# A change to a kernel

A Trainium2 kernel in raw Bass. Each change is traced through the code before it is run; then its result is given, and at the end why.

## The inputs

From the reference program:

~~~python
D_MODEL = 1024
BATCH = 1
SEQ = 256
DEPTH = 2
N_EVEN = (DEPTH + 1) // 2
N_ODD = DEPTH // 2
HEAD_DIM = 64
ATT_HEADS = D_MODEL // (2 * HEAD_DIM)
ATT_WIDTH = ATT_HEADS * HEAD_DIM
ROPE_DIM = HEAD_DIM // 4
ROPE_THETA = 500000.0
DILATED_BRANCHES = ((128, 1), (512, 4), (2048, 16))
ATT_BLOCK = 128
NEG_INF = -1e30
SSM_WIDTH = D_MODEL - ATT_WIDTH
SSM_GROUP = 16
SSM_GROUPS = SSM_WIDTH // SSM_GROUP
SSM_STATE = 64
EVEN_IN = 3 * ATT_WIDTH + SSM_WIDTH
LRU_WIDTH = D_MODEL
LRU_BLOCKS = 4
LRU_BLOCK_DIM = LRU_WIDTH // LRU_BLOCKS
CONV_WIDTH = 4
RG_C = 8.0
FFN_HIDDEN = -(-8 * D_MODEL // (3 * 256)) * 256
NORM_EPS = 1e-6
GRID_W = 64
ROPE_THETA_2 = 10000.0
Q_BLOCK = 128
EPS = 1e-6
N_MIXERS = 2
N_MEM = 256
MEM_HEADS = 4
MEM_HEAD_DIM = 128
MEM_W = MEM_HEADS * MEM_HEAD_DIM
MLA_HEADS = 8
MLA_Q_RANK = 384
MLA_KV_RANK = 256
MLA_NOPE = 128
MLA_ROPE = 64
MLA_V = 128
MLA_IN_W = MLA_Q_RANK + MLA_KV_RANK + MLA_ROPE
GQA_HEADS = 8
GQA_KV_HEADS = 2
GQA_HEAD_DIM = 128
def setup_inputs(seed=0):
    out = dict(first_inputs(seed))
    for name, value in second_inputs(seed + 1).items():
        if name != "x":
            out[name + "_2"] = value
    return out
def setup_inputs(seed=0):
    import zlib
    import numpy as np
    out = dict(_drawn_inputs(seed))
    spreads = {}
    factors = {'s5_a_re': 8.0,
     'rg_conv_b': 2.902,
     'rg_b_r': 8.0,
     'rg_b_i': 8.0,
     'mem_norm_2': 8.0,
     'norm_mix_2': 6.133,
     'memq_norm_2': 8.0,
     'memk_norm_2': 8.0,
     'mla_q_a_norm_2': 8.0,
     'mla_kv_a_norm_2': 8.0,
     'mla_q_norm_2': 8.0,
     'mla_k_norm_2': 8.0,
     'gqa_q_norm_2': 8.0,
     'gqa_k_norm_2': 8.0}
    for name, (base, spread) in spreads.items():
        noise = np.random.default_rng([zlib.crc32(name.encode()), seed]).standard_normal(out[name].shape)
        drawn = base * np.exp(spread * noise) if base else spread * noise
        out[name] = __import__('jax').numpy.asarray(drawn.astype(out[name].dtype))
    for name, factor in factors.items():
        out[name] = (out[name] * factor).astype(out[name].dtype)
    return out
~~~

## The kernel

This version passes the check below. Parts that the changes do not touch are left out, as marked.

~~~python
import numpy as np
import concourse.bass as bass
from concourse import mybir
from collections import namedtuple
from contextlib import ExitStack
F = 2816
CH = 2048
NR = 3
NW = 3
EV_OUT = (0, 2, 4, 6)
OUT0 = (0, 2, 8, 10, 4, 6)
def cut(name, lead, k0, nk, cols):
# ... lines 13 to 77 left out
        at = 0
# ... lines 79 to 109 left out
        elif name in ("s5_a_re", "s5_a_im"):
# ... lines 111 to 135 left out
    col = np.tile(np.arange(64, dtype=np.float32), 4)
    ax = dim // 2
    inv = (np.float32(10000.0) ** (-np.arange(0, ax, 2, dtype=np.float32) / np.float32(ax))).astype(np.float32)
    cs, sn = [], []
    for pos in (row, col):
        ang = (pos[:, None] * inv).astype(np.float32)
# ... lines 142 to 145 left out
def tables():
# ... lines 147 to 150 left out
    bias = np.where(c > 0, np.log(np.maximum(c, 1)), -1e30)
    two = lambda a: a.reshape(2, 128, 256).transpose(1, 0, 2).reshape(128, 512)
    inv = (np.float32(500000.0) ** (-(np.arange(8, dtype=np.float32) * np.float32(2.0) / np.float32(16)))).astype(np.float32)
# ... lines 154 to 158 left out
def numbered(names):
    return {n: i + 1 for i, n in enumerate(names.split())}
# ... lines 161 to 169 left out
    def up(self):
        self.n += 1
        return 1
SIGNALS = """w0 w1 w2 hi lo used
# ... lines 174 to 180 stand in the diff
Signals = namedtuple("Signals", SIGNALS)
NAMED_RSTD = """row0 p10 p11 row1 p20 p21 row2 mem0 memk0 p30 p31 row3 p40 p41 row4
    zq pe zk mem1 n0 nk0 zm qp memk1 n1 nk1 row5 row6 g0 g2 g1 g3 row7"""
RSTD = numbered(NAMED_RSTD)
# ... lines 185 to 188 left out
GT = counted(("memk0", 2), ("qt0", 2), ("kt0", 2), ("qmt", 2), ("qpt", 2), ("memk1", 2), ("qt1", 2), ("kt1", 2),
             ("g0", 2), ("g2", 1), ("g1", 2), ("g3", 2))
HSUM = numbered("memk0 n0 nk0 zm qp memk1 n1 nk1")
SO = dict(memk0=8, zq=20, zk=22, zm=26, pe=24, memk1=8, qp=42, n0=34, nk0=8, n1=34, nk1=8, g3=26, g2=20, g0=8, g1=34)
def program(nc, A, PLAN, NCH):
    f32, f32r, i32 = mybir.dt.float32, mybir.dt.float32r, mybir.dt.int32
    ALU, ACT, AX = mybir.AluOpType, mybir.ActivationFunctionType, mybir.AxisListType
    MUL, ADD, SUB = ALU.mult, ALU.add, ALU.subtract
    TWO_PI = 6.283185307179586
    MAGIC = 12582912.0
    C1, C2 = 6.28125, float(np.float32(0.0019350051879882812))
    C3 = TWO_PI - C1 - C2
    sc_mla, sc_mem = 192.0 ** -0.5, 128.0 ** -0.5
    top = ExitStack()
    with top:
        S = Signals(*[top.enter_context(nc.semaphore("s_" + n)) for n in SIGNALS.split()])
        scope = [top]
        def sb(name, shape, dt=f32):
            return scope[-1].enter_context(nc.sbuf_tensor(name, shape, dt))
        X = sb("X", [128, 2, 1024])
        HTh, HTl = sb("HTh", [128, 8, 256], f32r), sb("HTl", [128, 8, 256], f32r)
        with ExitStack() as sc:
# ... lines 211 to 213 left out
            CQ_, _ = sb("CQ", [128, 16, 32]), sb("YAlgap", [128, 512])
            RT = sb("RT", [128, 16, 128])
            scope.pop()
        YAh, YAl = sb("YAh", [128, 12, 256], f32r), sb("YAl", [128, 12, 256], f32r)
        RAW = sb("RAW", [128, NR, CH])
        WH, WL = sb("WH", [128, NW, CH], f32r), sb("WL", [128, NW, CH], f32r)
        BC = sb("BC", [128, 1024])
        ident = sb("ident", [128, 128])
        cst = sb("cst", [128, NCOL])
        st = sb("st", [128, 64])
        mh = sb("mh", [128, 16])
        YG = sb("YG", [128, 2, 1024])
        JK = sb("JK", [128, 1024])
        PS = top.enter_context(nc.psum_tensor("PS", [128, 8, 512], f32))
        def col(name, i=0, n=1):
            return cst[:, COL[name] + i:COL[name] + i + n]
# ... lines 230 to 237 left out
                out += [sb(key + n, [128, 2, 2, 256]) for n in ("TH", "SG", "AN")]
                scope.pop()
            return out
        FB = [None] * 4
        with ExitStack() as sc:
# ... lines 243 to 245 left out
            inv = sb("inv", [128, 8])
# ... lines 247 to 253 left out
            K0 = sb("K0", [128, 4, 32])
            pos = sb("pos", [128, 2], i32)
# ... lines 256 to 262 stand in the diff
            W = sb("W", [128, 4, 4, 128])
            WAT = (0, 3, 2, 1)
# ... lines 265 to 268 left out
            CC, AB = (YG[:, i, :].rearrange("p (r j c) -> p r j c", r=2, j=16) for i in range(2))
            hp = sb("hp", [128, 2])
# ... lines 271 to 285 left out
        with ExitStack() as sc:
# ... lines 287 to 292 left out
            KZ = sb("KZ", [128, 2, 512])
# ... lines 294 to 297 left out
        with ExitStack() as sc:
# ... lines 299 to 305 left out
            ZA, ZB, ZC, ZD = (sb(f"Z{i}", [128, 2, 512]) for i in range(4))
            RP, RQ = (BC[:, 512 * i:512 * i + 512].rearrange("p (h d) -> p h d", d=64) for i in range(2))
# ... lines 308 to 323 left out
            Y3 = sb("A3Y", [128, 2, 512])
            scope.pop()
# ... lines 326 to 335 stand in the diff
            return (YAh, YAl, 8 + k) if k < 4 else (MHh, MHl, k - 4)
        MEM_BANKS = ((0, 1, 6, 7), (4, 5, 6, 7))
        FFNS = ("ffn0", "ffn1", "ffn2", "ffn3")
        WHEN = (3, 5, 5, 5, 5, 3, 3, 3)
        FPAIRS = ((0, 1), (6, 7), (2, 3))
# ... lines 341 to 344 left out
        def turn_n(ed, t, j):
            return 4 * ed + 2 * t + j + 1
        def htlo_n(ed, t, k):
            return 16 * ed + 8 * t + k + 1
# ... lines 349 to 356 left out
        HEADS2 += [dict(parts=[(QMT[:, h, :], KM[0][:, h, :])], v=[VM[0][:, kt, 128 * h:128 * h + 128] for kt in range(2)],
                        banks=(4, 5), at=128 * h) for h in range(4)]
# ... lines 359 to 362 left out
        HEADS3 += [dict(parts=[(QMg[:, h, :], KM[1][:, h, :])], v=[VM[1][:, kt, 128 * h:128 * h + 128] for kt in range(2)],
                        banks=(6, 7), at=128 * h) for h in range(4)]
        def pe(e):
# ... lines 366 to 372 left out
            def product(c, out, src, k, t, w, start, stop):
                hi, lo = src
                ts = slice(128 * t, 128 * t + 128)
# ... lines 376 to 384 left out
            def turn(ed, t, halves=(0, 1)):
                for j in halves:
                    if ed:
                        e.wait_ge(S.x, x_n(ed, t, j))
                    for i in range(4):
# ... lines 390 to 423 stand in the diff
                    e.wait_ge(S.lo, c + 4)
                    last = min(k + per, nkt) - 1
                    while k <= last:
                        for t in range(2):
                            if before:
                                before(k, t)
                            w = slice(off + (k % per) * N, off + (k % per + 1) * N)
                            hi, lo, kk = src(k) if callable(src) else (*src, k)
# ... lines 432 to 439 left out
            def wide_mm(cs, ed, src_of, before, behind=None, free0=None):
# ... lines 441 to 445 left out
                def both(c, k, t, between=None):
                    hi, lo, j = src_of(k)
# ... lines 448 to 462 left out
                for t in range(2):
                    for i in range(4):
                        c = cs[n - 2 + i // 2]
                        if t == 0 and i % 2 == 0:
                            e.wait_ge(S.lo, c + 4)
                            before(n - 2 + i // 2)
                        tk = both(c, 2 * n - 4 + i, t, next_turn if t == 1 and i == 3 and ed < 8 else None)
                        if t == 0 and i == 3:
# ... lines 471 to 477 stand in the diff
                    b = 4 + g % 2
                    if g > 1:
                        e.wait_ge(S.ylo, fold_n(f, g - 2))
                    for t in range(2):
                        e.wait_ge(S.an, gt_n(f, g, t))
                        for j in range(2):
# ... lines 484 to 490 stand in the diff
                            e.wait_ge(S.an, gt_n(f, g - 3, t))
                    rows_mm(cs[2 * g:2 * g + 2], 4, 8, 512, (HTh, HTl), FPAIRS[g % 3], freed)
                    fold(g - 1)
                wide_mm(cs[22:], ed + 1, lambda k: ydst(f, k), lambda ci: e.wait_ge(S.ylo, fold_n(f, ci)), lambda: fold(10))
            def b_turn():
                e.wait_ge(S.pd, PD["AB_"])
                for ri in range(2):
                    for q in range(4):
                        tk = transp(PS[:, 6 + ri, 128 * q:128 * q + 128], AB[:, ri, 4 * q:4 * q + 4, :].rearrange("p j c -> p (j c)"))
                tk.then_inc(S.bet, 1)
            def direct_terms():
# ... lines 502 to 509 left out
            def b_u(q):
                if q:
                    e.wait_ge(S.bread, q)
                for half in range(2):
                    if half:
                        e.wait_ge(S.bhalf, q + 1)
                    for par, B in enumerate((BBe, BB)):
                        for ri in range(2):
                            for j in (2 * half, 2 * half + 1):
                                rows, o = slice(32 * j, 32 * j + 32), 256 * half + 128 * ri
                                tk = e.matmul(PS[:, 4 + j % 2, o:o + 128], B[rows, ri, q, :], uT[rows, q, par:256:2],
                                              start=half == 0 and par == 0 and ri == 0, stop=half == 1 and par == 1 and ri == 1)
                    tk.then_inc(S.bu if half else S.bhalf, 1)
# ... lines 523 to 541 left out
            def glu():
                c = PLAN["glu"][0]
                e.wait_ge(S.lo, c + 4)
                e.wait_ge(S.gl, 1)
                for k in range(4):
                    for m in range(4):
                        w = slice(512 * k + 128 * m, 512 * k + 128 * m + 128)
                        tk = mm3(PS[:, 4 + m // 2, 256 * (m % 2):256 * (m % 2) + 256], WH[:, c % NW, w], WL[:, c % NW, w],
                                 YAh[:, 8 + k, :], YAl[:, 8 + k, :], k == 0 and m % 2 == 0, k == 3 and m % 2 == 1)
                tk.then_inc(S.used, 1)
            def attention0():
# ... lines 553 to 583 left out
                def finish(g):
                    if g == 0:
                        e.wait_ge(S.ssm, 4)
                    else:
                        e.wait_ge(S.ol, 1)
                    four(7, Y0, 0, lambda j, t: e.wait_ge(S.yt, 2 * g + t + 1) if j == 0 else None).then_inc(S.ytp, 1)
# ... lines 590 to 592 left out
                for h in range(9):
# ... lines 594 to 597 left out
                    if h:
# ... lines 599 to 605 stand in the diff
                    if h > 1:
# ... lines 607 to 635 left out
                def finish(h0):
                    G = (base + h0) // 4
                    for jp in range(2):
                        four(heads[h0]["banks"][jp], Y, jp,
                             lambda j, t: e.wait_ge(S.yt, 2 * G + t + 1) if j == 0 and jp == 0 else None).then_inc(S.ytp, 1)
# ... lines 641 to 668 left out
            HT = (HTh, HTl)
# ... lines 670 to 679 stand in the diff
                e.wait_ge(S.bbe, 2)
                b_u(0)
            def q_ready(jp, t):
                if t == 0:
                    e.wait_ge(S.ev, 5 + jp)
# ... lines 685 to 689 left out
            def q_turn():
                pairs(Qn, (0, 1), q_ready)
            def k_turn():
                pairs(Kn, (0, 1), k_ready)
            def k_free(k, t):
                if k == 0:
                    e.wait_ge(S.ev, t + 1)
# ... lines 697 to 708 stand in the diff
                    e.wait_ge(S.ol, 1)
                elif ci == 1:
# ... lines 711 to 717 stand in the diff
                    if g == 2:
# ... lines 719 to 886 left out
        def act(e):
            n_split = [1]
            def split_hi(c, w=slice(0, CH)):
                e.activation(WH[:, c % NW, w], RAW[:, c % NR, w], ACT.Copy).then_inc(S.hi, 1)
            def feed(c, ed=0):
                while n_split[0] <= min(c + NW, NCH - 1):
                    n = n_split[0]
                    e.wait_ge((S.w0, S.w1, S.w2)[n % NR], 16 * ((n - 1) // NR + 1))
                    if n >= NW:
                        e.wait_ge(S.used, n - NW + 1)
                    if ed:
                        e.activation(WH[:, n % NW, 0:1024], RAW[:, n % NR, 0:1024], ACT.Copy).then_inc(S.hi2, 1)
                        split_hi(n, slice(1024, CH))
                    else:
                        split_hi(n)
                    n_split[0] = n + 1
# ... lines 903 to 906 left out
            def turn(ed, t, then=None):
                name, gi = GAINS[ed]
                ts = slice(128 * t, 128 * t + 128)
                for j in range(2):
                    e.wait_ge(S.turn, turn_n(ed, t, j))
                    for i in range(4):
                        k = 4 * j + i
                        tk = copy(HTh[:, k, ts], PS[:, 4 + 2 * t + j, 128 * i:128 * i + 128], col(name, gi + k))
                    tk.then_inc(S.hthi, 1)
                    if then:
                        then(j)
# ... lines 918 to 930 left out
            def edge_mm(cs, ed):
                turn(ed, 1)
                feed(cs[0] - 1)
                row_squares(ed)
                feed(cs[0])
            def rows_mm(cs, hook=None, last=True):
                for ci, c in enumerate(cs):
                    if last or ci < len(cs) - 1:
                        feed(c)
                    if hook:
                        hook(ci)
# ... lines 942 to 1002 left out
            def mem_hi(i):
                for j in range(4):
                    e.wait_ge(S.mt, 4 * i + j + 1)
                    for k in (2 * j, 2 * j + 1):
                        hi, _, kk = mem_tile(i, k)
# ... lines 1008 to 1020 left out
            e.dma_start(cst[:, :], A["cols"][:, :]).then_inc(S.c_c, 16)
            e.dma_start(pos[:, :], A["pos"][:, :]).then_inc(S.c_p, 16)
            e.dma_start(inv[:, :], A["tab"][:, 896:904]).then_inc(S.c_i, 16)
            e.wait_ge(S.fills, 1)
            copy(st[:, 62:64], mh[:, 0:2])
# ... lines 1026 to 1039 stand in the diff
                    e.wait_ge(S.c_t, 16)
                    e.wait_ge(S.pd, PD["PH"])
# ... lines 1042 to 1060 left out
            def gelu():
# ... lines 1062 to 1064 left out
                copy(YAh[:, 8:12, :], yq[:, :, :]).then_inc(S.gh, 1)
            def pairs(n, dst, banks, scale=1.0):
                for jp in range(2):
                    e.wait_ge(S.uq, 2 * n + jp + 1)
                    copy(dst[:, 2 * jp:2 * jp + 2, :], pair(banks[jp]), scale).then_inc(S.pairs, 1)
# ... lines 1070 to 1104 stand in the diff
            copy(K0[:, :, :], PS[:, 6, 0:128].rearrange("p (q o) -> p q o", q=4)).then_inc(S.k0, 1)
            e.wait_ge(S.uq, 2)
            evac_in("ev_q", (2, 3), Qn)
            feed(PLAN["ev_q"][1])
            angles(2)
            table(2)
            feed(PLAN["ev_k"][0])
            angles(3)
# ... lines 1113 to 1118 stand in the diff
            evac_in("ev_v", (2, 3), Vn)
            feed(PLAN["ev_v"][1])
            def attn_out(n, b, i0):
                e.wait_ge(S.ytp, n)
                copy(YAh[:, i0:i0 + 2, :], pair(b)).then_inc(S.oh, 1)
            def attention0():
                for h in range(10):
# ... lines 1126 to 1139 left out
                        copy(dst[:, 384:512], src[:, 384:512]).then_inc(S.pta, 1)
                    if h == 6:
# ... lines 1142 to 1148 stand in the diff
                e.activation(T0[:, :, :], PS[:, 4:6, :].rearrange("p a (b c) -> p (a b) c", b=2), ACT.Tanh, scale=0.5).then_inc(S.glua, 1)
                feed(c)
# ... lines 1151 to 1157 stand in the diff
                elif g == 2:
                    e.wait_ge(S.lama, 1)
                    e.activation(L(0), L(0), ACT.Exp, scale=-1.0).then_inc(S.lama, 1)
            ffn(0, 1, decay_rates)
# ... lines 1162 to 1164 left out
            def od_turn(g):
                for jp in range(2):
                    i0 = (4 * g + 2 * jp) % 8
                    e.wait_ge(S.zt, 2 * g + jp + 1)
                    if g < 2:
                        copy(XB[:, i0:i0 + 2, 3:259], pair(4 + jp))
                        for i in range(2):
                            tk = e.activation(XC[:, i0 + i, :], pair(4 + jp)[:, i, :], ACT.Identity,
                                              bias=col("rg_conv_b", i0 + i), scale=col("rg_conv_w", 24 + i0 + i))
# ... lines 1174 to 1410 left out
        def dve(e):
            n_split = [1]
            dv = Tally()
            def split_lo(c, w=slice(0, CH)):
                e.tensor_tensor(WL[:, c % NW, w], RAW[:, c % NR, w], WH[:, c % NW, w].bitcast(f32), SUB).then_inc(S.lo, 1)
            def feed(c, ed=0):
                while n_split[0] <= min(c + NW, NCH - 1):
                    n = n_split[0]
                    if ed:
                        e.wait_ge(S.hi2, ed)
                        e.tensor_tensor(WL[:, n % NW, 0:1024], RAW[:, n % NR, 0:1024], WH[:, n % NW, 0:1024].bitcast(f32), SUB)
                    e.wait_ge(S.hi, n + 4)
                    split_lo(n, slice(1024, CH) if ed else slice(0, CH))
                    n_split[0] = n + 1
# ... lines 1425 to 1430 left out
            def turn(ed, t, then=None):
                name, gi = GAINS[ed]
                ts = slice(128 * t, 128 * t + 128)
                for j in range(2):
                    e.wait_ge(S.hthi, turn_n(ed, t, j))
                    for i in range(4):
                        k = 4 * j + i
                        rest(HTl[:, k, ts], PS[:, 4 + 2 * t + j, 128 * i:128 * i + 128], HTh[:, k, ts], col(name, gi + k)).then_inc(S.htlo, 1)
                    if then:
                        then(j)
# ... lines 1441 to 1455 left out
            def edge_mm(cs, ed):
                turn(ed, 1)
                feed(cs[0] - 1)
                feed(cs[0])
            def rows_mm(cs, hook=None):
                for ci, c in enumerate(cs):
                    feed(c)
                    if hook:
                        hook(ci)
# ... lines 1465 to 1486 left out
            def ffn(f, ed, beside=None):
                cs = PLAN[FFNS[f]]
                TH, SG, AN = FB[f][2:]
# ... lines 1490 to 1533 left out
            def reduce_2pi(x, n):
                k = pd.n
                e.tensor_scalar(n, x, 1.0 / TWO_PI, MAGIC, MUL, ADD).then_inc(S.pd, pd.up())
                e.wait_ge(S.pd, pd.n)
                e.tensor_scalar(n, n, MAGIC, None, SUB).then_inc(S.pd, pd.up())
                for cc in (C1, C2, C3):
                    e.wait_ge(S.pd, pd.n)
                    e.scalar_tensor_tensor(x, n, -cc, x, MUL, ADD).then_inc(S.pd, pd.up())
                e.wait_ge(S.pd, pd.n)
                e.tensor_scalar(x, x, 3.1415925, -3.1415925, ALU.min, ALU.max).then_inc(S.pd, pd.up())
# ... lines 1544 to 1547 left out
            e.wait_ge(S.pa, PA["DT"])
            e.tensor_tensor(R, col("s5_a_re", 0, 16), DT, MUL).then_inc(S.pd, pd.up())
            e.tensor_tensor(THE, col("s5_a_im", 0, 16), DT, MUL).then_inc(S.pd, pd.up())
            e.wait_ge(S.pd, PD["TH"])
# ... lines 1552 to 1604 stand in the diff
                e.tensor_tensor(AB[:, 0, :, :], AB[:, 0, :, :], CT_, SUB).then_inc(S.pd, pd.up())
                e.tensor_tensor(AB[:, 1, :, :], BS[:, 0, :, :], ai, MUL).then_inc(S.pd, pd.up())
                e.tensor_tensor(CU_, BS[:, 1, :, :], ar, MUL).then_inc(S.pd, pd.up())
                e.wait_ge(S.pd, PD["h5"])
                e.tensor_tensor(AB[:, 1, :, :], AB[:, 1, :, :], CU_, ADD).then_inc(S.pd, pd.up())
# ... lines 1610 to 1615 stand in the diff
                e.tensor_tensor(CFo[:, 0, :, :], CFo[:, 0, :, :], CT_, SUB).then_inc(S.pd, pd.up())
                e.tensor_tensor(CFo[:, 1, :, :], CC[:, 0, :, :], fi, MUL).then_inc(S.pd, pd.up())
                e.tensor_tensor(CU_, CC[:, 1, :, :], fr, MUL).then_inc(S.pd, pd.up())
                e.wait_ge(S.pd, PD["f5"])
                e.scalar_tensor_tensor(CFo[:, 1, :, :], CFo[:, 1, :, :], -1.0, CU_, MUL, SUB).then_inc(S.pd, pd.up())
# ... lines 1621 to 1634 left out
            def rotate(q):
# ... lines 1636 to 1646 left out
                e.wait_ge(S.bread, q + 1)
                for r in range(2):
                    e.tensor_tensor(Gq[:, r, :, :], Gq[:, r, :, :], T2[:, 1 - r, :, :], SUB).then_inc(S.dv, dv.up())
                rotated[q] = dv.n
            def scan(q):
# ... lines 1652 to 1657 stand in the diff
                if q:
                    e.wait_ge(S.ch, q)
                e.wait_ge(S.dv, dv.n)
# ... lines 1661 to 1671 stand in the diff
            scan(0)
            feed(PLAN["ev_q"][0])
# ... lines 1674 to 1686 left out
            def attn_lo(n, b, i0):
                e.wait_ge(S.oh, n)
                rest(YAl[:, i0:i0 + 2, :], pair(b), YAh[:, i0:i0 + 2, :]).then_inc(S.ol, 1)
# ... lines 1690 to 1700 left out
            def attention0():
# ... lines 1702 to 1711 left out
                for h in range(9):
                    step(h)
                    if h < 8:
                        for t in range(2):
# ... lines 1716 to 1720 left out
                            e.tensor_tensor_reduce(out=SM0[:, h % 2, t, 0:n], in0=PS[:, h % 2, 256 * t:256 * t + n], in1=cbias[:, t, 0:n],
                                                   scale=-1.0, scalar=3e38, op0=ADD, op1=ALU.min, accum_out=M0[:, h, t:t + 1]).then_inc(S.mx, 1)
                    if h == 6:
                        divide(0, slice(0, 4), Y0, den0, (6, 6), (0, 256), 256, 64, 8, 4, 0)
                    elif h == 7:
# ... lines 1726 to 1742 stand in the diff
                e.wait_ge(S.dv, dv.n)
                e.reciprocal(L(1), L(1)).then_inc(S.dv, dv.up())
# ... lines 1745 to 2023 left out
        def pool(e):
# ... lines 2025 to 2043 left out
            def gain_row(i, ed):
                e.wait_ge(S.x, x_n(ed, 1, 1))
                e.dma_start(BC[:, :], A["rows"][:, 1024 * i:1024 * i + 1024]).then_inc(S.c_bc, 16)
            def mem_rows():
                for t in range(2):
                    e.dma_start(MN[:, t, :], A["mem"][128 * t:128 * t + 128, :]).then_inc(S.c_mem, 16)
            e.memset(mh[:, :], -0.5).then_inc(S.fills, 1)
# ... lines 2051 to 2063 stand in the diff
            e.tensor_tensor(CFe[:, 0, :, :], CFo[:, 0, :, :], ar, MUL).then_inc(S.pp, 1)
            e.tensor_tensor(CP_[:, :, :], CFo[:, 1, :, :], ai, MUL).then_inc(S.pp, 1)
            e.wait_ge(S.pp, PP["e2"])
            e.tensor_tensor(CFe[:, 0, :, :], CFe[:, 0, :, :], CP_[:, :, :], ADD).then_inc(S.pp, 1)
# ... lines 2068 to 2071 left out
            ropes = Tally()
# ... lines 2073 to 2139 left out
        def sync(e):
            def weights(c):
                if c >= NR:
                    e.wait_ge(S.lo, c + 1)
                e.dma_start(RAW[:, c % NR, :], A["w"][c]).then_inc((S.w0, S.w1, S.w2)[c % NR], 16)
            e.dma_start(X[:, 0, :], A["x"][0:128, :]).then_inc(S.c_x0, 16)
            e.dma_start(ident[:, :], A["tab"][:, 0:128]).then_inc(S.c_id, 16)
            e.dma_start(RAW[:, 0, 0:512], A["w"][0, :, 0:512]).then_inc(S.w0a, 16)
# ... lines 2148 to 2160 stand in the diff
            for t in range(2):
                e.wait_ge(S.x, x_n(8, t, 0))
                e.dma_start(A["out"][128 * t:128 * t + 128, 0:512], X[:, t, 0:512]).then_inc(S.c_o0, 16)
# ... lines 2164 to 2184 left out
    PLAN, order = plan()
# ... lines 2186 to 2200 left out
    A = {n: nc.dram_tensor("in_" + n, v.shape, mybir.dt.from_np(v.dtype), kind="ExternalInput").ap() for n, v in arrays.items()}
# ... lines 2202 to 2205 left out
~~~

## The check

Each version is built for the chip and then run in the instruction-level simulator with its race detector on. The run must end, and the outputs must be finite and agree with the reference within bounds. A version can fail by a data race, a semaphore race, a deadlock, NaN or inf, wrong values, a read of memory that it has not written, or a refusal by the build. The simulator fills memory that was never written with NaN and refuses most reads of bytes that still belong to an earlier tile.

## Change 1, to the kernel above

~~~diff
--- before.py
+++ after.py
@@ -174,7 +174,7 @@
     c_c c_id c_x0 c_x1 c_p c_i c_t c_B c_C c_m c_S c_bc c_tb c_gr c_mem c_o0 c_o1
     fills half turn hthi htlo x yg sq var rs hi2 rowsq hsq
     rsx th sg an fold yhi ylo
-    w0a w0b w0c w0d pa pd pp rt rtz dv ev pairs uq rope ropes bhalf bu ang sab trig nr bread bet bbe k0p k0 ch w ssm gy gh gl
+    w0a w0b w0c w0d hi1 lo1 pa pd pf pg pp rt rtz dv ev pairs uq rope ropes bhalf bu ang sab trig nr bread bet bbe k0p k0 ch w ssm gy gh gl
     qk mx ex tp pta ptd pv yt ytp oh ol glua glud
     lama lamd zo zt xg conv cph cpl gt tg odth odaa b4 b1 b2 b3 b8 b9 b10
     mt mhi mlo msq hsum kz vm z nz gturn gout ct cth ctl gq kv kpp kpt"""
@@ -256,7 +256,7 @@
             s5 = sb("s5", [128, 16, 16])
             DT, R, THE, PH, SN, CS, N1, N2, DEN, FR, FI = (s5[:, i, :] for i in range(11))
             ARE, R2 = s5[:, 11, :], s5[:, 12, :]
-            ang, angn = sb("ang", [128, 2, 8]), sb("angn", [128, 2, 8])
+            ang, angn, angm = (sb(n, [128, 2, 8]) for n in ("ang", "angn", "angm"))
             rc, rsn = sb("rc", [128, 2, 2, 8]), sb("rsn", [128, 2, 2, 8])
             posf = sb("posf", [128, 2])
             cosT = sb("cosT", [128, 2, 4, 128])
@@ -326,10 +326,11 @@
         FB[3] = ffn_buffers("ffn3")
         L = lambda i: lm[:, i, :]
         JK2 = JK[:, :].rearrange("p (a b) -> p a b", a=2)
-        PD = numbered("R TH a1 a2 a3 a4 a5 THE PH posf g0 g1 b1 b2 b3 b4 b5 ANG ANGN N1 SN CS CSm AA AB DEN REC p q s FR r u v FI "
-                      "R2 h1 h2 h3 h4 h5 AB_ f1 f2 f3 f4 f5 CF")
+        PD = numbered("R TH a1 a2 a3 a4 a5 THE PH AA AB DEN REC R2 SN CS h1 h2 h3 h4 h5 AB_ f1 f2 f3 f4 f5 CF")
         PP = numbered("e1 e2 e3 e4 e5 CF")
-        PA = numbered("DT angn N1 rope SN CS")
+        PF = numbered("CSm p q s FR r u v FI")
+        PG = numbered("posf g0 g1 b1 b2 m1 a1 m2 a2 m3 a3 ANG")
+        PA = numbered("DT N1 SN CS angn rope")
         def mem_tile(i, k):
             if i:
                 return HTh, HTl, k
@@ -390,34 +391,45 @@
                         k = 4 * j + i
                         tk = transp(PS[:, 4 + 2 * t + j, 128 * i:128 * i + 128], X[:, t, 128 * k:128 * k + 128])
                     tk.then_inc(S.turn, 1)
-            def edge_mm(cs, per, N, banks, ed, free1=None):
-                def edge_product(c, t, k, w):
-                    ts = slice(128 * t, 128 * t + 128)
-                    out = PS[:, banks[t], 0:N]
-                    if k % 4 == 0:
-                        e.wait_ge(S.hthi, turn_n(ed, t, k // 4))
-                    e.matmul(out, HTh[:, k, ts], WH[:, c % NW, w], start=k == 0, stop=False)
-                    e.matmul(out, HTh[:, k, ts], WL[:, c % NW, w], start=False, stop=False)
-                    e.wait_ge(S.htlo, htlo_n(ed, t, k))
-                    return e.matmul(out, HTl[:, k, ts], WH[:, c % NW, w], start=False, stop=k == 7)
-                for k in range(8):
-                    c, w = cs[k // per], slice((k % per) * N, (k % per + 1) * N)
-                    if c == 0:
-                        e.wait_ge(S.lo, k + 1)
-                    elif k % per == 0:
-                        e.wait_ge(S.lo, c + 4)
-                    edge_product(c, 0, k, w)
-                    if k == WHEN[ed]:
-                        if free1:
-                            free1()
-                        turn(ed, 1, (0,))
-                    elif k == WHEN[ed] + 1:
-                        turn(ed, 1, (1,))
-                for k in range(8):
-                    c, w = cs[k // per], slice((k % per) * N, (k % per + 1) * N)
-                    tk = edge_product(c, 1, k, w)
-                    if k % per == per - 1:
-                        tk.then_inc(S.used, 1)
+            def edge_product(ed, c, out, t, k, w):
+                ts = slice(128 * t, 128 * t + 128)
+                if k % 4 == 0:
+                    e.wait_ge(S.hthi, turn_n(ed, t, k // 4))
+                e.matmul(out, HTh[:, k, ts], WH[:, c % NW, w], start=k == 0, stop=False)
+                e.matmul(out, HTh[:, k, ts], WL[:, c % NW, w], start=False, stop=False)
+                e.wait_ge(S.htlo, htlo_n(ed, t, k))
+                return e.matmul(out, HTl[:, k, ts], WH[:, c % NW, w], start=False, stop=k == 7)
+            def first_edge():
+                for c in range(2):
+                    for t in range(2):
+                        for i in range(4):
+                            k = 4 * c + i
+                            if t == 0 and c == 0:
+                                e.wait_ge(S.lo, i + 1)
+                            elif t == 0 and i == 0:
+                                e.wait_ge(S.lo1, 1)
+                            elif t == 0 and i == 2:
+                                e.wait_ge(S.lo, 5)
+                            tk = edge_product(0, c, PS[:, t, :], t, k, slice(512 * i, 512 * i + 512))
+                            if c == 0 and t == 0 and i == 0:
+                                e.wait_ge(S.c_x1, 16)
+                                turn(0, 1, (0,))
+                            elif c == 0 and t == 1 and i == 0:
+                                turn(0, 1, (1,))
+                    tk.then_inc(S.used, 1)
+            def edge_mm(cs, per, N, banks, ed):
+                for t in range(2):
+                    for k in range(8):
+                        c, w = cs[k // per], slice((k % per) * N, (k % per + 1) * N)
+                        if t == 0 and k % per == 0:
+                            e.wait_ge(S.lo, c + 4)
+                        tk = edge_product(ed, c, PS[:, banks[t], 0:N], t, k, w)
+                        if t == 0 and k == WHEN[ed]:
+                            turn(ed, 1, (0,))
+                        elif t == 0 and k == WHEN[ed] + 1:
+                            turn(ed, 1, (1,))
+                        elif t and k % per == per - 1:
+                            tk.then_inc(S.used, 1)
             def rows_mm(cs, per, nkt, N, src, banks, before=None, hook=None, off=0, keep=None, at=None):
                 k = 0
                 for ci, c in enumerate(cs):
@@ -471,7 +483,7 @@
                             tk.then_inc(S.half, 1)
                         if t == 1 and i % 2:
                             tk.then_inc(S.used, 1)
-            def ffn(f, ed, free1=None):
+            def ffn(f, ed):
                 cs = PLAN[FFNS[f]]
                 AN = FB[f][4]
                 def fold(g):
@@ -484,7 +496,7 @@
                             o = j * 256 + t * 128
                             tk = transp(PS[:, b, o:o + 128], AN[:, g % 2, t, 128 * j:128 * j + 128])
                     tk.then_inc(S.fold, 1)
-                edge_mm(cs[0:2], 4, 512, FPAIRS[0], ed, free1)
+                edge_mm(cs[0:2], 4, 512, FPAIRS[0], ed)
                 for g in range(1, 11):
                     def freed(k, t):
                         if k == 0 and g > 2:
@@ -599,7 +611,7 @@
                         pv(h - 1)
                     if h == 5:
                         finish(0)
-                finish(1)
+                return finish
             def attention_ahead(base, heads, P, PT, Y, ready, fill, pvfree, tfree=None):
                 def products(h):
                     ready(h)
@@ -670,10 +682,9 @@
             e.wait_ge(S.c_id, 16)
             e.wait_ge(S.c_x0, 16)
             turn(0, 0)
-            edge_mm(PLAN["ev_u"], 4, 512, (0, 1), 0, lambda: e.wait_ge(S.c_x1, 16))
+            first_edge()
             def u_turn():
                 pairs(Qn, (4, 5), lambda jp, t: e.wait_ge(S.ev, t + 1) if jp == 0 else None)
-                b_turn()
             def b_first():
                 e.wait_ge(S.c_B, 16)
                 e.wait_ge(S.pairs, 2)
@@ -697,12 +708,15 @@
             def v_free(k, t):
                 if k == 0:
                     e.wait_ge(S.ev, 3 + t)
-            rows_mm(PLAN["ev_q"], 4, 8, 512, HT, (2, 3), at={1: [u_turn], 2: [b_first]})
+            rows_mm(PLAN["ev_q"], 4, 8, 512, HT, (2, 3), at={2: [u_turn], 3: [b_turn], 5: [b_first]})
             rows_mm(PLAN["ev_k"], 4, 8, 512, HT, (0, 1), k_free,
-                    at={0: [lambda: b_u(1)], 1: [direct_terms], 3: [lambda: c_h(0)], 5: [lambda: b_u(2)]})
+                    at={0: [lambda: b_u(1)], 1: [direct_terms], 4: [lambda: c_h(0)], 6: [lambda: b_u(2)], 7: [lambda: c_h(1)]})
             rows_mm(PLAN["ev_v"], 4, 8, 512, HT, (2, 3), v_free,
-                    at={0: [lambda: c_h(1), lambda: b_u(3)], 3: [q_turn], 5: [lambda: c_h(2)], 6: [k_turn]})
-            attention0()
+                    at={0: [lambda: b_u(3)], 3: [q_turn, lambda: c_h(2)], 6: [k_turn]})
+            finish0 = attention0()
+            def ev_behind():
+                finish0(1)
+                glu()
             def ev_ready(ci):
                 if ci == 0:
                     e.wait_ge(S.pta, 8)
@@ -711,7 +725,7 @@
                     e.wait_ge(S.ol, 2)
                 elif ci == 2:
                     e.wait_ge(S.glud, 2)
-            wide_mm(PLAN["ev_out"], 1, lambda k: (YAh, YAl, EV_OUT[k // 2] + k % 2), ev_ready, glu)
+            wide_mm(PLAN["ev_out"], 1, lambda k: (YAh, YAl, EV_OUT[k // 2] + k % 2), ev_ready, ev_behind)
             ffn(0, 1)
             def od_turn(g):
                 for jp in range(2):
@@ -1026,14 +1040,20 @@
             e.wait_ge(S.c_c, 16)
             e.activation(DT, col("s5_log_dt", 0, 16), ACT.Exp).then_inc(S.pa, 1)
             e.wait_ge(S.pd, PD["R"])
-            e.activation(R, R, ACT.Exp)
+            e.activation(R, R, ACT.Exp).then_inc(S.pa, 1)
             def first_split(i):
                 e.wait_ge((S.w0a, S.w0b, S.w0c, S.w0d)[i], 16)
                 split_hi(0, slice(512 * i, 512 * i + 512))
             turn(0, 0, lambda j: first_split(j))
             first_split(2)
             first_split(3)
-            feed(-2)
+            def second_split(j):
+                if j == 0:
+                    e.wait_ge(S.w1, 16)
+                    e.activation(WH[:, 1, 0:1024], RAW[:, 1, 0:1024], ACT.Copy).then_inc(S.hi1, 1)
+                    split_hi(1, slice(1024, CH))
+                    n_split[0] = 2
+            turn(0, 1, second_split)
             def angles(q):
                 C = cosT[:, q % 2, :, :]
                 if q == 0:
@@ -1070,35 +1090,45 @@
             def evac_in(name, banks, dst):
                 e.wait_ge(S.used, PLAN[name][1] + 1)
                 evac(banks, dst, S.ev)
+            def decay_sines():
+                e.wait_ge(S.pd, PD["DEN"])
+                e.wait_ge(S.fills, 2)
+                e.activation(N1, THE, ACT.Abs).then_inc(S.pa, 1)
+                e.activation(SN, THE, ACT.Sin).then_inc(S.pa, 1)
+                e.wait_ge(S.pa, PA["N1"])
+                e.activation(CS, N1, ACT.Sin, bias=hp[:, 0:1], scale=-1.0).then_inc(S.pa, 1)
+            def rope_sines():
+                e.wait_ge(S.pg, PG["ANG"])
+                e.activation(angn[:, :, :], ang[:, :, :], ACT.Abs).then_inc(S.pa, 1)
+                e.wait_ge(S.pa, PA["angn"])
+                for hh in range(2):
+                    e.activation(rsn[:, :, hh, :], ang[:, :, :], ACT.Sin)
+                    tk = e.activation(rc[:, :, hh, :], angn[:, :, :], ACT.Sin, bias=hp[:, 0:1], scale=-1.0)
+                tk.then_inc(S.pa, 1)
+            def decays(q):
+                e.activation(RT[:, 4 * q:4 * q + 4, 1:128].rearrange("p (b h) t -> p b h t", b=2),
+                             R2[:, 4 * q:4 * q + 4].rearrange("p (h b) -> p b h", h=2).unsqueeze(3).to_broadcast([128, 2, 2, 127]),
+                             ACT.Copy).then_inc(S.rt, 1)
+            feed(PLAN["ev_u"][0] - 1)
+            decay_sines()
             e.wait_ge(S.c_x0, 16)
             e.wait_ge(S.c_x1, 16)
-            def sines():
-                e.wait_ge(S.pd, PD["ANG"])
-                e.activation(angn[:, :, :], ang[:, :, :], ACT.Abs).then_inc(S.pa, 1)
-                e.activation(N1, THE, ACT.Abs).then_inc(S.pa, 1)
-                e.wait_ge(S.pd, PD["ANGN"])
-                for hh in range(2):
-                    e.activation(rsn[:, :, hh, :], ang[:, :, :], ACT.Sin)
-                    tk = e.activation(rc[:, :, hh, :], angn[:, :, :], ACT.Sin)
-                tk.then_inc(S.pa, 1)
-                e.activation(SN, THE, ACT.Sin).then_inc(S.pa, 1)
-                e.wait_ge(S.pd, PD["N1"])
-                e.activation(CS, N1, ACT.Sin).then_inc(S.pa, 1)
-            turn(0, 1)
-            sines()
-            feed(PLAN["ev_u"][0] - 1)
             row_squares(0)
-            angles(0)
-            angles(1)
             feed(PLAN["ev_u"][0])
             e.wait_ge(S.rs, RSTD["row0"])
             evac_in("ev_u", (0, 1), Qn)
-            feed(PLAN["ev_u"][1])
+            angles(0)
             pairs(0, uT, (4, 5))
             e.wait_ge(S.bet, 1)
             for ri in range(2):
                 copy(BBe[:, ri, :, :], PS[:, 6 + ri, :].rearrange("p (q s) -> p q s", q=4)).then_inc(S.bbe, 1)
+            feed(PLAN["ev_u"][1])
             table(0)
+            angles(1)
+            rope_sines()
+            e.wait_ge(S.pd, PD["R2"])
+            for q in range(4):
+                decays(q)
             feed(PLAN["ev_q"][0])
             table(1)
             e.wait_ge(S.k0p, 1)
@@ -1113,6 +1143,7 @@
             evac_in("ev_k", (0, 1), Kn)
             feed(PLAN["ev_k"][1])
             table(3)
+            e.activation(st[:, 60:62], mh[:, 0:2], ACT.Exp)
             pairs(1, QT, (0, 1), 0.125)
             feed(PLAN["ev_v"][0])
             pairs(2, KT, (0, 1))
@@ -1142,7 +1173,6 @@
                         attn_out(1, 7, 0)
                     elif h == 8:
                         gelu()
-                attn_out(2, 7, 2)
             def gated():
                 c = PLAN["glu"][0]
                 e.wait_ge(S.used, c + 1)
@@ -1151,7 +1181,7 @@
                 e.wait_ge(S.glud, 1)
                 copy(YAh[:, 4:8, :], T0[:, :, :]).then_inc(S.glua, 1)
             attention0()
-            wide_mm(PLAN["ev_out"], 1, after=(gated,))
+            wide_mm(PLAN["ev_out"], 1, lambda: attn_out(2, 7, 2), (gated,))
             def decay_rates(g):
                 if g == 1:
                     e.activation(L(0), col("rg_lam", 0, 8), ACT.Abs).then_inc(S.lama, 1)
@@ -1552,53 +1582,36 @@
             reduce_2pi(THE, N1)
             e.wait_ge(S.pd, PD["THE"])
             e.tensor_scalar(PH, THE, 1.0 / TWO_PI, None, MUL).then_inc(S.pd, pd.up())
+            AR, AI = col("s5_a_re", 0, 16), col("s5_a_im", 0, 16)
+            e.tensor_tensor(N1, AR, AR, MUL).then_inc(S.pd, pd.up())
+            e.tensor_tensor(N2, AI, AI, MUL).then_inc(S.pd, pd.up())
             turn(0, 0, first_split)
             first_split(2)
             first_split(3)
-            feed(-2)
-            e.wait_ge(S.c_p, 16)
-            e.tensor_copy(posf[:, :], pos[:, :]).then_inc(S.pd, pd.up())
-            e.wait_ge(S.c_i, 16)
-            e.wait_ge(S.pd, PD["posf"])
-            for t in range(2):
-                e.tensor_scalar(ang[:, t, :], inv[:, :], posf[:, t:t + 1], None, MUL).then_inc(S.pd, pd.up())
-            e.wait_ge(S.pd, PD["g1"])
-            reduce_2pi(ang[:, :, :], angn[:, :, :])
-            turn(0, 1)
-            e.wait_ge(S.pa, PA["angn"])
-            e.tensor_scalar(angn[:, :, :], angn[:, :, :], -1.0, TWO_PI / 4, MUL, ADD).then_inc(S.pd, pd.up())
-            e.wait_ge(S.pa, PA["N1"])
-            e.tensor_scalar(N1, N1, -1.0, TWO_PI / 4, MUL, ADD).then_inc(S.pd, pd.up())
-            AR, AI = col("s5_a_re", 0, 16), col("s5_a_im", 0, 16)
+            def second_split(j):
+                if j == 0:
+                    e.wait_ge(S.hi1, 1)
+                    e.tensor_tensor(WL[:, 1, 0:1024], RAW[:, 1, 0:1024], WH[:, 1, 0:1024].bitcast(f32), SUB).then_inc(S.lo1, 1)
+                    e.wait_ge(S.hi, 5)
+                    split_lo(1, slice(1024, CH))
+                    n_split[0] = 2
+            turn(0, 1, second_split)
+            e.wait_ge(S.pd, PD["AB"])
+            e.tensor_tensor(DEN, N1, N2, ADD).then_inc(S.pd, pd.up())
+            e.wait_ge(S.pd, PD["DEN"])
+            e.reciprocal(DEN, DEN).then_inc(S.pd, pd.up())
+            e.wait_ge(S.pa, PA["DT"] + 1)
+            e.tensor_tensor(R2, R, R, MUL).then_inc(S.pd, pd.up())
+            feed(PLAN["ev_u"][0] - 1)
             e.wait_ge(S.pa, PA["SN"])
             e.tensor_tensor(SN, SN, R, MUL).then_inc(S.pd, pd.up())
             e.wait_ge(S.pa, PA["CS"])
             e.tensor_tensor(ARE, CS, R, MUL).then_inc(S.pd, pd.up())
-            e.wait_ge(S.pd, PD["CS"])
-            e.tensor_scalar(CS, ARE, -1.0, None, ADD).then_inc(S.pd, pd.up())
-            e.tensor_tensor(N1, AR, AR, MUL).then_inc(S.pd, pd.up())
-            e.tensor_tensor(N2, AI, AI, MUL).then_inc(S.pd, pd.up())
-            e.wait_ge(S.pd, PD["AB"])
-            e.tensor_tensor(DEN, N1, N2, ADD).then_inc(S.pd, pd.up())
-            e.wait_ge(S.pd, PD["DEN"])
-            e.reciprocal(DEN, DEN).then_inc(S.pd, pd.up())
-            e.tensor_tensor(N1, CS, AR, MUL).then_inc(S.pd, pd.up())
-            e.tensor_tensor(N2, SN, AI, MUL).then_inc(S.pd, pd.up())
-            e.wait_ge(S.pd, PD["q"])
-            e.tensor_tensor(FR, N1, N2, ADD).then_inc(S.pd, pd.up())
-            e.wait_ge(S.pd, PD["s"])
-            e.tensor_tensor(FR, FR, DEN, MUL).then_inc(S.pd, pd.up())
-            e.tensor_tensor(N1, SN, AR, MUL).then_inc(S.pd, pd.up())
-            e.tensor_tensor(N2, CS, AI, MUL).then_inc(S.pd, pd.up())
-            e.wait_ge(S.pd, PD["u"])
-            e.tensor_tensor(FI, N1, N2, SUB).then_inc(S.pd, pd.up())
-            e.wait_ge(S.pd, PD["v"])
-            e.tensor_tensor(FI, FI, DEN, MUL).then_inc(S.pd, pd.up())
-            e.tensor_tensor(R2, R, R, MUL).then_inc(S.pd, pd.up())
             wide16 = lambda a: a.unsqueeze(2).to_broadcast([128, 16, 32])
             ar, ai, fr, fi = wide16(ARE), wide16(SN), wide16(FR), wide16(FI)
             def late_b():
                 e.wait_ge(S.c_S, 16)
+                e.wait_ge(S.pd, PD["CS"])
                 e.tensor_tensor(AB[:, 0, :, :], BS[:, 0, :, :], ar, MUL).then_inc(S.pd, pd.up())
                 e.tensor_tensor(CT_, BS[:, 1, :, :], ai, MUL).then_inc(S.pd, pd.up())
                 e.wait_ge(S.pd, PD["h2"])
@@ -1610,6 +1623,7 @@
             def late_c():
                 e.wait_ge(S.c_C, 16)
                 e.wait_ge(S.pd, PD["AB_"])
+                e.wait_ge(S.pf, PF["FI"])
                 e.tensor_tensor(CFo[:, 0, :, :], CC[:, 0, :, :], fr, MUL).then_inc(S.pd, pd.up())
                 e.tensor_tensor(CT_, CC[:, 1, :, :], fi, MUL).then_inc(S.pd, pd.up())
                 e.wait_ge(S.pd, PD["f2"])
@@ -1652,6 +1666,7 @@
                 Gq, flat = G[:, q % 2, :, :, :], lambda a: a.rearrange("p j t -> p (j t)")
                 if q == 0:
                     e.wait_ge(S.rtz, 1)
+                e.wait_ge(S.rt, q + 1)
                 e.wait_ge(S.dv, rotated[q])
                 for r in range(2):
                     e.tensor_tensor_scan(flat(Gq[:, r, :, :]), flat(RT[:, 4 * q:4 * q + 4, :]), flat(Gq[:, r, :, :]), 0.0, MUL, ADD).then_inc(S.dv, dv.up())
@@ -1661,11 +1676,10 @@
                 e.tensor_tensor(W[:, 0:2, :, :], Gq, cosT[:, q % 2, :, :].unsqueeze(1).to_broadcast([128, 2, 4, 128]), MUL).then_inc(S.w, 1)
                 e.tensor_tensor(W[:, 2:4, :, :], Gq, SX[:, q % 2, :, :, :], MUL).then_inc(S.w, 1)
             rotated = {}
-            feed(PLAN["ev_u"][0] - 1)
             late_b()
             feed(PLAN["ev_u"][0])
+            late_c()
             table(0)
-            late_c()
             feed(PLAN["ev_u"][1])
             rotate(0)
             table(1)
@@ -1726,17 +1740,16 @@
                         attn_lo(1, 7, 0)
                 divide(1, slice(4, 8), Y0, den0, (6, 6), (0, 256), 256, 64, 16, 8, 1)
                 gelu_lo()
-                attn_lo(2, 7, 2)
             def gated():
                 e.wait_ge(S.glua, 1)
                 e.tensor_scalar(T0[:, :, :], T0[:, :, :], 0.5, 0.5, MUL, ADD).then_inc(S.dv, dv.up())
                 e.wait_ge(S.dv, dv.n)
                 e.tensor_tensor(T0[:, :, :], T0[:, :, :], yq[:, :, :], MUL).then_inc(S.glud, 1)
-                feed(PLAN["glu"][0])
                 e.wait_ge(S.glua, 2)
                 rest(YAl[:, 4:8, :], T0[:, :, :], YAh[:, 4:8, :]).then_inc(S.glud, 1)
+                feed(PLAN["glu"][0])
             attention0()
-            wide_mm(PLAN["ev_out"], 1, after=(gated,))
+            wide_mm(PLAN["ev_out"], 1, lambda: attn_lo(2, 7, 2), (gated,))
             def ratio():
                 e.wait_ge(S.lama, 2)
                 e.tensor_scalar(L(1), L(0), 2.0, None, ADD).then_inc(S.dv, dv.up())
@@ -2051,13 +2064,41 @@
             e.wait_ge(S.fills, 1)
             e.memset(hp[:, 0:1], TWO_PI / 4).then_inc(S.fills, 1)
             e.memset(hp[:, 1:2], MAGIC).then_inc(S.fills, 1)
-            e.wait_ge(S.pd, PD["R2"])
-            for q in range(4):
-                e.tensor_copy(RT[:, 4 * q:4 * q + 4, :].rearrange("p (b h) t -> p b h t", b=2),
-                              R2[:, 4 * q:4 * q + 4].rearrange("p (h b) -> p b h", h=2).unsqueeze(3).to_broadcast([128, 2, 2, 128])).then_inc(S.rt, 1)
-            e.wait_ge(S.rt, 4)
             e.memset(RT[:, :, 0:1], 0.0).then_inc(S.rtz, 1)
+            e.wait_ge(S.c_p, 16)
+            e.tensor_copy(posf[:, :], pos[:, :]).then_inc(S.pg, 1)
+            e.wait_ge(S.c_i, 16)
+            e.wait_ge(S.pg, PG["posf"])
+            for t in range(2):
+                e.tensor_scalar(ang[:, t, :], inv[:, :], posf[:, t:t + 1], None, MUL).then_inc(S.pg, 1)
+            e.wait_ge(S.pg, PG["g1"])
+            e.tensor_scalar(angn[:, :, :], ang[:, :, :], 1.0 / TWO_PI, MAGIC, MUL, ADD).then_inc(S.pg, 1)
+            e.wait_ge(S.pg, PG["b1"])
+            e.tensor_scalar(angn[:, :, :], angn[:, :, :], MAGIC, None, SUB).then_inc(S.pg, 1)
+            for cc, before, made in ((C1, "b2", "m1"), (C2, "a1", "m2"), (C3, "a2", "m3")):
+                e.wait_ge(S.pg, PG[before])
+                e.tensor_scalar(angm[:, :, :], angn[:, :, :], -cc, None, MUL).then_inc(S.pg, 1)
+                e.wait_ge(S.pg, PG[made])
+                e.tensor_tensor(ang[:, :, :], ang[:, :, :], angm[:, :, :], ADD).then_inc(S.pg, 1)
+            e.wait_ge(S.pg, PG["a3"])
+            e.tensor_scalar(ang[:, :, :], ang[:, :, :], 3.1415925, -3.1415925, ALU.min, ALU.max).then_inc(S.pg, 1)
             row_rsqrt(0)
+            AR, AI = col("s5_a_re", 0, 16), col("s5_a_im", 0, 16)
+            e.wait_ge(S.pd, PD["CS"])
+            e.tensor_scalar(CS, ARE, -1.0, None, ADD).then_inc(S.pf, 1)
+            e.wait_ge(S.pf, PF["CSm"])
+            e.tensor_tensor(N1, CS, AR, MUL).then_inc(S.pf, 1)
+            e.tensor_tensor(N2, SN, AI, MUL).then_inc(S.pf, 1)
+            e.wait_ge(S.pf, PF["q"])
+            e.tensor_tensor(FR, N1, N2, ADD).then_inc(S.pf, 1)
+            e.wait_ge(S.pf, PF["s"])
+            e.tensor_tensor(FR, FR, DEN, MUL).then_inc(S.pf, 1)
+            e.tensor_tensor(N1, SN, AR, MUL).then_inc(S.pf, 1)
+            e.tensor_tensor(N2, CS, AI, MUL).then_inc(S.pf, 1)
+            e.wait_ge(S.pf, PF["u"])
+            e.tensor_tensor(FI, N1, N2, SUB).then_inc(S.pf, 1)
+            e.wait_ge(S.pf, PF["v"])
+            e.tensor_tensor(FI, FI, DEN, MUL).then_inc(S.pf, 1)
             e.wait_ge(S.pd, PD["CF"])
             wide16 = lambda a: a.unsqueeze(2).to_broadcast([128, 16, 32])
             ar, ai = wide16(ARE), wide16(SN)
@@ -2148,13 +2189,13 @@
             e.dma_start(RAW[:, 0, 512:1024], A["w"][0, :, 512:1024]).then_inc(S.w0b, 16)
             e.dma_start(RAW[:, 0, 1024:1536], A["w"][0, :, 1024:1536]).then_inc(S.w0c, 16)
             e.dma_start(RAW[:, 0, 1536:2048], A["w"][0, :, 1536:2048]).then_inc(S.w0d, 16)
+            e.dma_start(X[:, 1, :], A["x"][128:256, :]).then_inc(S.c_x1, 16)
             weights(1)
-            e.dma_start(X[:, 1, :], A["x"][128:256, :]).then_inc(S.c_x1, 16)
             weights(2)
+            e.dma_start(BC[:, :], A["s5"][:, 1024:2048]).then_inc(S.c_S, 16)
             e.dma_start(tt[:, :], A["tab"][:, 640:896]).then_inc(S.c_t, 16)
-            e.dma_start(BC[:, :], A["s5"][:, 1024:2048]).then_inc(S.c_S, 16)
+            e.dma_start(YG[:, 0, :], A["s5"][:, 2048:3072]).then_inc(S.c_C, 16)
             e.dma_start(BB[:, :, :, :], A["s5"][:, 0:1024].rearrange("p (r q s) -> p r q s", r=2, q=4)).then_inc(S.c_B, 16)
-            e.dma_start(YG[:, 0, :], A["s5"][:, 2048:3072]).then_inc(S.c_C, 16)
             e.dma_start(cbias[:, :, :], A["tab"][:, 128:640].rearrange("p (t k) -> p t k", t=2)).then_inc(S.c_m, 16)
             for c in range(NR, NCH):
                 weights(c)
~~~

### Trace

1. The diff, hunk by hunk.
 - Signals: adds `hi1 lo1 pf pg`.
 - Buffers: adds `angm`, 64 bytes a partition.
 - Number tables: `PD` is shortened, `PF` and `PG` are new, `PA` becomes `"DT N1 SN CS angn rope"`.
 - PE: `edge_product` is lifted out, `first_edge` replaces the first `edge_mm` (PSUM banks 0, 1 and 6, 7; `lo`, `lo1`, `hthi`, `htlo`, `used`), and `free1` is dropped.
 - PE: `finish(1)` moves behind `glu` scheduling; `b_turn`, `b_first`, `c_h` and `b_u` get new places.
 - ACT: `R` Exp gains `.then_inc(S.pa, 1)`; `second_split`, `decay_sines`, `rope_sines` and `decays` are added; `sines` is removed; `attn_out(2, ...)` moves.
 - DVE: N1/N2 squares come earlier, `second_split` is added, the FR/FI chain and angle reduction leave, and `S.rt` is waited on in `scan`.
 - Pool: takes the angle reduction (`pg`) and the FR/FI chain (`pf`); the RT fill moves to ACT.
 - SP: the order of DMAs changes.

2. `PD` against the DVE increments. R and TH give 1 and 2. `reduce_2pi(THE, N1)` makes 1 + 1 + 3 + 1 = 6 increments: a1 to a5 = 3 to 7, THE = 8. PH = 9, AA = 10, AB = 11, DEN = 12, REC = 13, R2 = 14, SN = 15, CS = 16. The code issues them in exactly this order, then h1 onward. The count agrees.

3. `PG` against Pool. `posf` 1, the two `ang` multiplies 2 and 3 (g0, g1), b1 = 4, b2 = 5. The loop gives m1 6, a1 7, m2 8, a2 9, m3 10, a3 11, and the clamp gives ANG = 12. Each wait names the preceding increment. `angm` is written before `ang + angm` reads it. `PF`: CSm 1, p 2, q 3, s 4, FR 5, r 6, u 7, v 8, FI 9; the nine instructions match. All operands are SBUF, so the Pool rule against PSUM is kept.

4. First edge, for deadlock. c=0, t=0, i=0 needs `lo` 1, `hthi` 1 and `htlo` 1, which come from turn(0,0) and first_split(0). PE then waits for `c_x1` and issues the half turn, so `S.turn` reaches 3. ACT turn(0,1) j=0 copies bank 6 and raises `hthi` to 3. DVE raises `htlo` to 9 and beyond. PE's t=1, i=0 needs `hthi` 3 and `htlo` 9, then issues the second half turn. For c=1, `lo1` 1 covers columns 0:1024, and `lo` 5 covers the rest: four quarter splits plus `split_lo(1, ...)`. `hi` 5 matches likewise. `used` rises once per c. No cycle here.

5. Does ACT's new `bet` wait block? `b_turn` waits for `PD["AB_"]`. DVE reaches `late_b` after `feed(PLAN["ev_u"][0] - 1)`, whose chunk ACT splits before `decay_sines`. `late_b` needs nothing later from ACT, so this closes. Banks 6 and 7 of turn(0,1) were already read, since DVE finishes that turn before AB_.

6. `PA` against the ACT increments of `S.pa`. `numbered` gives `i + 1`: DT = 1, N1 = 2, SN = 3, CS = 4, angn = 5, rope = 6. The printed increments are:
 - `e.activation(DT, ...Exp).then_inc(S.pa, 1)`: value 1
 - `e.activation(R, R, ACT.Exp).then_inc(S.pa, 1)`: value 2
 - `e.activation(N1, THE, ACT.Abs)`: value 3
 - `e.activation(SN, THE, ACT.Sin)`: value 4
 - `e.activation(CS, N1, ACT.Sin, ...)`: value 5
 - angn Abs: value 6
 - last rope Sin: value 7
 The new increment on R has no name in the table. Does the DVE side make up for it? Only `e.wait_ge(S.pa, PA["DT"] + 1)` does, for R at 2, and it is right. Every other name is one too low. In the old code R's Exp raised nothing, and DT angn N1 rope SN CS counted 1 to 6 correctly.

7. Follow the effect on SN. DVE runs `e.wait_ge(S.pa, PA["SN"])`, that is 3, then `e.tensor_tensor(SN, SN, R, MUL)`. The value 3 arrives when the Abs into N1 completes. ACT's Sin into SN is the next instruction and raises 4 only when it ends. So DVE reads and writes SN while ACT may still be writing it. Does another wait order them? The preceding feed waits for `S.hi`, raised by ACT splits before `decay_sines`, so it says nothing about SN. Nothing orders the pair.

8. Follow CS. DVE waits for `PA["CS"]` = 4, raised by the Sin into SN, then multiplies `CS` into `ARE`. The Sin into CS raises only 5, so this is unordered too. On ACT itself, `e.wait_ge(S.pa, PA["N1"])` = 2 was already met by R's Exp, so the Sin reading N1 has no completion wait on the Abs. In `rope_sines`, `PA["angn"]` = 5 is already met by CS, leaving the Abs into `angn` and the Sin reading it back to back without a wait. The Trainium skill's VectorE page measures a ScalarE accumulator result read stale in the next op without a semaphore; program order is not enough.

9. Remaining places. `S.fills` 2 follows mh and then hp[:,0:1] in Pool order, with hp[:,1:2] behind it as 3. Whether Pool completions can swap there is a lesser question than the table. `decays` writes columns 1:128 and Pool's memset writes column 0, so they are disjoint; `scan` waits for both `rtz` and `rt` q + 1. R2 is complete by `PD["R2"]`. The moved `finish0(1)` has its ACT and DVE partners in a hook of `wide_mm` whose body is left out.

10. Weighing. The off-by-one in `PA` is certain. Its first cross-engine victim is SN, followed by CS, and N1 and angn are exposed within ACT. The increments all come from ACT in a fixed sequence, so the fault is not in which increment meets a wait but in the memory left unordered. Stale s5 bytes could produce wrong values afterwards, but the race detector should name the SN, CS or N1 access first. The forecast is a data race.

Verdict before the run: it fails with a data race (chance of passing: 3 in 100).

### Result

The version failed with a data race.

~~~text
RaceCondition: Single-core race (core 0)
READ(s5) without proper synchronization with prior op WRITE(s5) which is Activation instruction #30, but this READ is only synchronized with Activation instructions through #28.
Prior Instruction I-744 : ACT Activation wait:S[s_fills]>=2 out=[dt.float32@s5_set+96:[[256, 128], [1, 16]]] in=[dt.float32@s5_set+32:[[256, 128], [1, 16]], 0, 1, 0] func=ActivationFunctionType.Abs  update:S[s_pa]++1
Current Instruction I-747 : ACT Activation wait:S[s_pa]>=2 out=[dt.float32@s5_set+80:[[256, 128], [1, 16]]] in=[dt.float32@s5_set+96:[[256, 128], [1, 16]], dt.float32@hp_set:[[2, 128], [1, 1]], -1, 0] func=ActivationFunctionType.Sin  update:S[s_pa]++1
~~~

## Trying a fix

Steps 6 and 8 already found this fault: `PA["N1"]` is 2, the count that R's Exp raises. The message's I-747, the Sin into `CS`, waits for only that `s_pa` 2, while I-744, the Abs into `N1` and Activation instruction #30, raises 3; only #28 is covered. `PA` needs an entry for the new increment, which also mends SN, CS, angn and rope.

~~~diff
--- before.py
+++ after.py
@@ -331,5 +331,5 @@
         PF = numbered("CSm p q s FR r u v FI")
         PG = numbered("posf g0 g1 b1 b2 m1 a1 m2 a2 m3 a3 ANG")
-        PA = numbered("DT N1 SN CS angn rope")
+        PA = numbered("DT R N1 SN CS angn rope")
         def mem_tile(i, k):
             if i:
~~~

With the new name, `PA` gives R 2, N1 3, SN 4, CS 5, angn 6 and rope 7, exactly the seven increments, and `PA["DT"] + 1` still means R. Each wait then covers its producer, and no wait exceeds the total. The risks left are `S.fills` at 2 with a third increment behind it, and the moved `finish0(1)` with hooks in left-out bodies. The printed orders of `pd`, `pf` and `pg` close, so a pass is more likely than not. Chance of passing: 77 in 100.

The patched version passed the check.

The run confirms that the shifted `PA` table was the fault; nothing was run on a chip. The patch cures it: each printed wait by name now reaches its own producer, and no overlap or part of the change is given up. That "rope" is mended rests on left-out lines, since no printed line waits for `PA["rope"]`. The printed `PA["DT"] + 1` stays right, though it depends on R following DT; `PA["R"]` would name the same count.

## Why change 1 failed

A read needs a wait or an explicit drain that covers its writer's completion: the message and the wait arithmetic decide this case. Before the change R's Exp raised nothing, and ACT's last Sin waited for `PD["N1"]`, which DVE raised after its own wait for the Abs. On a chip, DVE's early wait can pass while the Sin into `SN` is unfinished; engines run independently by the Trainium skill's overview, so stale `SN` is a real hazard (not run).

The trace in hindsight. The forecast was right. Step 6 decided it with the count of `S.pa`, and step 8 reached the very pair reported.
Step 1 is false in "`finish(1)` moves behind `glu` scheduling": `ev_behind` calls `finish0(1)` before `glu()`. Step 5 is false in "ACT's new `bet` wait", since that wait is an unchanged line, and in "`late_b` needs nothing later from ACT": it waits for `PD["CS"]`, behind DVE's waits on the sines. Those sines precede the `bet` wait, so no cycle follows. Step 8 is false in "back to back": in `rope_sines` the Sin from `ang` into `rsn` stands between the Abs into `angn` and the first Sin that reads `angn`, though the wait between them is indeed already met.
Step 9 left the order of Pool's two `hp` memsets open. The patched version keeps those lines, so the check accepts them. The SN, CS and angn races of steps 7 and 8 are gone there.

To carry over. When an instruction gains an increment on a semaphore whose wait values come from a table of names, recount every increment in issue order against the table, since one patched wait leaves all later names short by one.
